# A change to a kernel

A Trainium2 kernel in raw Bass. Each change is traced through the code before it is run; then its result is given, and at the end why.

## The inputs

From the reference program:

~~~python
D_MODEL = 1024
BATCH = 1
SEQ = 512
DEPTH = 1
SGU_WIDTH = D_MODEL
SGU_GROUPS = 8
SGU_GROUP_DIM = SGU_WIDTH // SGU_GROUPS
CHUNK = 128
HEAD_DIM = 64
N_Q_HEADS = D_MODEL // HEAD_DIM
N_KV_HEADS = N_Q_HEADS // 4
Q_PER_KV = N_Q_HEADS // N_KV_HEADS
WINDOW = 128
BLOCK = 128
ROPE_DIM = HEAD_DIM // 4
ROPE_THETA = 500000.0
ATTN_WIDTH = N_Q_HEADS * HEAD_DIM
KV_WIDTH = N_KV_HEADS * HEAD_DIM
D_FF = 4 * D_MODEL
EPS = 1e-6
IN_SPLITS = (SGU_WIDTH, SGU_WIDTH, ATTN_WIDTH, KV_WIDTH, KV_WIDTH, D_MODEL, D_MODEL)
IN_WIDTH = sum(IN_SPLITS)
kernel_name = "hybrid_gated_sgu_swa_sink_block"
_drawn_inputs = setup_inputs
def setup_inputs(seed: int = 0) -> dict:
    key = jax.random.key(seed)
    ks = jax.random.split(key, 20)
    f32 = jnp.float32
    def nrm(k, shape, scale):
        return jax.random.normal(k, shape, dtype=f32) * scale
    def gain(k, shape):
        return 1.0 + 0.05 * jax.random.normal(k, shape, dtype=f32)
    x = jax.random.normal(ks[0], (BATCH, SEQ, D_MODEL), dtype=f32)
    offset = jax.random.randint(ks[1], (BATCH, 1), 0, 4096, dtype=jnp.int32)
    positions = offset + jnp.arange(SEQ, dtype=jnp.int32)[None, :]
    return {
        "x": x,
        "positions": positions,
        "w_in": nrm(ks[2], (DEPTH, D_MODEL, IN_WIDTH), D_MODEL ** -0.5),
        "ln_v_gain": gain(ks[3], (DEPTH, SGU_WIDTH)),
        "ln_v_bias": nrm(ks[4], (DEPTH, SGU_WIDTH), 0.02),
        "w_spatial": nrm(ks[5], (DEPTH, SGU_GROUPS, CHUNK, CHUNK), CHUNK ** -0.5),
        "b_spatial": gain(ks[6], (DEPTH, SGU_GROUPS, CHUNK)),
        "sinks": nrm(ks[7], (DEPTH, N_Q_HEADS), 0.5),
        "w_a": nrm(ks[8], (DEPTH, SGU_WIDTH, D_MODEL), SGU_WIDTH ** -0.5),
        "w_b": nrm(ks[9], (DEPTH, ATTN_WIDTH, D_MODEL), ATTN_WIDTH ** -0.5),
        "w_o": nrm(ks[10], (DEPTH, D_MODEL, D_MODEL), D_MODEL ** -0.5),
        "norm_mix_pre": gain(ks[11], (DEPTH, D_MODEL)),
        "norm_mix_post": gain(ks[12], (DEPTH, D_MODEL)),
        "w_ff_in": nrm(ks[13], (DEPTH, D_MODEL, D_FF), D_MODEL ** -0.5),
        "w_ff_out": nrm(ks[14], (DEPTH, D_FF, D_MODEL), D_FF ** -0.5),
        "norm_ff_pre": gain(ks[15], (DEPTH, D_MODEL)),
        "norm_ff_post": gain(ks[16], (DEPTH, D_MODEL)),
    }
def setup_inputs(seed=0):
    import zlib
    import numpy as np
    out = dict(_drawn_inputs(seed))
    spreads = {}
    factors = {'ln_v_gain': 2.96, 'ln_v_bias': 7.304, 'sinks': 8.0}
    for name, (base, spread) in spreads.items():
        noise = np.random.default_rng([zlib.crc32(name.encode()), seed]).standard_normal(out[name].shape)
        drawn = base * np.exp(spread * noise) if base else spread * noise
        out[name] = __import__('jax').numpy.asarray(drawn.astype(out[name].dtype))
    for name, factor in factors.items():
        out[name] = (out[name] * factor).astype(out[name].dtype)
    return out
~~~

## The kernel

This version passes the check below. Parts that the changes do not touch are left out, as marked.

~~~python
from contextlib import ExitStack
import numpy as np
import concourse.bass as bass
from concourse import mybir
F32 = mybir.dt.float32
F32R = mybir.dt.float32r
I32 = mybir.dt.int32
ACT = mybir.ActivationFunctionType
ALU = mybir.AluOpType
P = 128
D = 1024
S = 512
TT = S // P
KT = D // P
HD = 64
NQ = D // HD
NKV = NQ // 4
QPK = NQ // NKV
NH = NQ + 2 * NKV
ROT = HD // 4 // 2
GROUPS = 8
FF = 4 * D
IN_W = 3 * D + 2 * NKV * HD + 2 * D
EPS = 1e-6
SCRATCH = 1024
ROOT_MEAN = D ** -0.5
NEG = -1e30
WARM_UP = 40
SLOTS = 4
UNIT = KT * P
COL = 512
C_U, C_V, C_Q = 0, D, 2 * D
C_KV = C_Q + D
C_GATES = C_KV + 2 * NKV * HD
U_QKV = 0
U_SIDE = U_QKV + 12
SIDE = 3 * KT
U_VSGU = U_SIDE + SIDE
U_WB = U_VSGU + 8
U_WA = U_WB + 8
U_WO = U_WA + 8
U_FF = U_WO + 8
CHUNKS = 4
FF_UNITS = FF // P // CHUNKS
PAIRS = FF_UNITS // 2
PRODUCTS = ["P1", "P5", "P6", "P7", "P4", "P3", "P2"]
ITEMS = FF_UNITS + 2 * len(PRODUCTS)
UNITS = U_FF + CHUNKS * ITEMS
LEFT = {"P1": 0, "P2": 1, "P4": 2, "P5": 3, "P6": 4, "P7": 5, "P3": 6}
ROTATING = ["P1", "P6", "P4", "P2"]
SUMS = ["T1a", "T1b", "T3a", "T2a", "T2b", "T3b", "T4a", "T4b"]
def item(c, n):
    return c * ITEMS + n
def product_item(c, name, h):
    return item(c, FF_UNITS + 2 * PRODUCTS.index(name) + h)
def up_slot(m):
    n = m % FF_UNITS
    return n if n < SLOTS else n % 2
def up_loads(m):
    return U_FF // SLOTS + sum(up_slot(x) == up_slot(m) for x in range(m + 1))
def ff_unit(m):
    return item(m // FF_UNITS, m % FF_UNITS)
def _pe_counts():
    unit_done, bank_done, n = {}, {}, 0
    def columns(first, units):
        nonlocal n
        for u in range(first, first + units):
            n += 1
            unit_done[u] = bank_done[u, 0] = n
    def rows(first, units, inside=SLOTS):
        nonlocal n
        last = first + units - 1
        for u in range(first, min(first + inside, last)):
            n += 1
            unit_done[u] = n
        if inside < units:
            for t in range(TT - 1):
                n += 1
                bank_done[last, t] = n
            for u in range(first + inside, last + 1):
                n += 1
                unit_done[u] = n
            bank_done[last, TT - 1] = n
        else:
            for t in range(TT):
                n += 1
                bank_done[last, t] = n
            unit_done[last] = n
    for b in range(3):
        rows(U_QKV + b * SLOTS, SLOTS)
    columns(U_SIDE, SIDE)
    for b in range(2):
        rows(U_VSGU + b * SLOTS, SLOTS)
    columns(U_WB, KT)
    columns(U_WA, KT)
    rows(U_WO, SLOTS)
    rows(U_WO + SLOTS, SLOTS, inside=0)
    for c in range(CHUNKS):
        columns(U_FF + item(c, 0), FF_UNITS)
        for name in PRODUCTS:
            u = U_FF + product_item(c, name, 0)
            if (c, name) != (CHUNKS - 1, PRODUCTS[-1]):
                n += 1
                unit_done[u] = n
            for p in range(2):
                n += 1
                bank_done[u + 1, p] = n
            unit_done[u + 1] = n
    return unit_done, bank_done
UNIT_DONE, BANK_DONE = _pe_counts()
BLOCK_COUNTS = SLOTS - 1 + TT
A_SIDE = 2 * TT
A_VSGU = A_SIDE + SIDE
A_WO = A_VSGU + 2 * TT
A_FF = A_WO + TT
V_KV = 0
V_WB = V_KV + TT
V_WA = V_WB + KT
V_WO = V_WA + KT
V_FF = V_WO + TT
Q_MIX = TT - 1
T_QK = TT
T_FF = T_QK + KT + NKV
SIDE_AHEAD = 4
STEPS = TT * NKV
SLOT_COUNT = STEPS + 2
SIDE_K_STEPS = (SIDE - SIDE_AHEAD) * KT
WO_ORDER = {
# ... lines 129 to 135 left out
def _before(kind, other):
    order = WO_ORDER["act"]
    return [sum(k == other for k, _ in order[:order.index((kind, t))]) for t in range(TT)]
SQX_BEFORE, SQ_BEFORE = _before("sq", "sqx"), _before("sqx", "sq")
def k_steps_until(slot):
    light, heavy, drain = 7, 10, 6
    if slot >= STEPS:
        return SIDE_K_STEPS - (SLOT_COUNT - 1 - slot) * drain
    return light * min(slot + 1, NKV) + heavy * max(slot + 1 - NKV, 0)
def side_finished(slot):
    before = k_steps_until(slot - 1) // KT if slot else 0
    return range(SIDE_AHEAD + before, SIDE_AHEAD + k_steps_until(slot) // KT)
def mix_groups_after(unit):
    return {3: [0, 1], 4: [2, 3], 5: [4, 5], 6: [6, 7]}.get(unit, [])
def _two_pi_parts():
    rest, parts = 2 * np.pi, []
    for low in (-9, -21, -33):
        part = np.floor(rest * 2.0 ** -low) * 2.0 ** low
        parts.append(float(part))
        rest -= part
    return parts + [float(np.float32(rest))]
TWO_PI = _two_pi_parts()
ROUND = 1.5 * 2.0 ** 23
PI32 = 3.1415925
INV_FREQ = [float(np.float32(500000.0 ** (-2 * i / (2 * ROT)))) for i in range(ROT)]
def hybrid_block(nc, x, positions, w_in, ln_v_gain, ln_v_bias, w_spatial, b_spatial, sinks, w_a, w_b,
# ... lines 162 to 165 left out
    def rows(w):
        return w[0].rearrange("(k p) n -> p k n", p=P)
    w_in_v, w_a_v, w_b_v, w_o_v = rows(w_in), rows(w_a), rows(w_b), rows(w_o)
    w_ff_in_v, w_ff_out_v = rows(w_ff_in), rows(w_ff_out)
    with ExitStack() as ctx:
        def sem(name):
            return ctx.enter_context(nc.semaphore(name))
        def keep(name, shape, dt=F32):
            return ctx.enter_context(nc.sbuf_tensor(name, shape, dt))
        w_hi = keep("w_hi", [P, SLOTS, UNIT], F32R)
        w_lo = keep("w_lo", [P, SLOTS, UNIT], F32R)
        actB_hi = keep("actB_hi", [P, KT, S], F32R)
        actB_lo = keep("actB_lo", [P, KT, S], F32R)
        def group(stack, spec):
            return [stack.enter_context(nc.sbuf_tensor(n, s, d)) for n, s, d in spec]
# ... lines 181 to 184 left out
        ctx.enter_context(nc.sbuf_tensor("region_a", [P, 2 * KT * S], F32))
        w_raw = keep("w_raw", [P, SLOTS, UNIT])
# ... lines 187 to 244 left out
        ctx.enter_context(nc.sbuf_tensor("region_b", [P, 26624], F32))
        acc = ctx.enter_context(nc.psum_tensor("acc", [P, 4, COL], F32))
        aux = ctx.enter_context(nc.psum_tensor("aux", [P, 4, COL], F32))
# ... lines 248 to 255 left out
        w_loaded = [sem(f"w_loaded{j}") for j in range(SLOTS)]
        stored = sem("stored")
        hi_made, lo_made = sem("hi_made"), sem("lo_made")
        pe_done, acc_to_act, acc_to_dve = sem("pe_done"), sem("acc_to_act"), sem("acc_to_dve")
# ... lines 260 to 273 left out
        pT_masked = sem("pT_masked")
        o_done, o_part_made, o_sum_made = sem("o_done"), sem("o_part_made"), sem("o_sum_made")
        o_hi_made, o_lo_made = sem("o_hi_made"), sem("o_lo_made")
        sig_made, u_made, ln_summed = sem("sig_made"), sem("u_made"), sem("ln_summed")
        ws_turned, ws_copied = sem("ws_turned"), sem("ws_copied")
        ln_var, v_normed = sem("ln_var"), sem("v_normed")
        mix_done, a_made, a_hi, a_lo = sem("mix_done"), sem("a_made"), sem("a_hi"), sem("a_lo")
        merged, merged_hi, merged_lo = sem("merged"), sem("merged_hi"), sem("merged_lo")
        x1_made = sem("x1_made")
        down_loaded = [sem(f"down_loaded{j}") for j in range(PAIRS)]
        relu_made, sq_made, s_made, t_made = sem("relu_made"), sem("sq_made"), sem("s_made"), sem("t_made")
        op_hi_made, op_lo_made = sem("op_hi_made"), sem("op_lo_made")
        taken, merge_step = sem("taken"), sem("merge_step")
        ff_ready, ff_squared, gained, y_made = sem("ff_ready"), sem("ff_squared"), sem("gained"), sem("y_made")
        dve_step, act_step, pool_step = sem("dve_step"), sem("act_step"), sem("pool_step")
        q_pair = (actA_hi, actA_lo)
        t_raw = w_raw[:, 2:4].rearrange("p a (j n) -> p (a j) n", n=COL)
        def right_raw(name, h):
            pairs = slice(2 * h, 2 * h + 2)
            if name in ("P5", "P6", "P4"):
                return t_raw[:, pairs]
            row, col = {"P1": (0, 0), "P7": (0, 1), "P2": (1, 0), "P3": (1, 1)}[name]
            return down_raw[:, pairs, row, col * COL:(col + 1) * COL]
        block = ctx.enter_context(nc.Block())
        def stationary(ring, j):
            return ring[:, j].rearrange("p (k n) -> p k n", k=KT)
        def moving(ring, j):
            return ring[:, j].rearrange("p (k n) -> p k n", n=COL)
        @block.sync
        def _(sp):
            def slot_free(u):
                sp.wait_ge(lo_made, u - SLOTS + 1)
            def load_columns(j, w, col):
                sp.dma_start(stationary(w_raw, j), w[:, 0:KT, col]).then_inc(w_loaded[j], 16)
            def load_rows(j, w, k, col):
                sp.dma_start(moving(w_raw, j), w[:, k:k + 2, col]).then_inc(w_loaded[j], 16)
            def load_x(t):
                sp.dma_start(x0[:, t], x_v[:, t]).then_inc(x_in[t], 16)
# ... lines 312 to 339 left out
            sp.dma_start(ln_b[:], ln_v_bias[0:1, :].to_broadcast([P, D])).then_inc(sgu_in, 16)
            sp.dma_start(b_s[:], b_spatial[0:1].to_broadcast([P, GROUPS, P])).then_inc(sgu_in, 16)
            with sp.Fori(0, 2) as i:
                for j in range(SLOTS):
                    slot_free(i * SLOTS + (U_WB + j))
                    load_columns(j, w_b_v, bass.ds(i * (SLOTS * P) + j * P, P))
            with sp.Fori(0, 2) as i:
                for j in range(SLOTS):
                    slot_free(i * SLOTS + (U_WA + j))
                    load_columns(j, w_a_v, bass.ds(i * (SLOTS * P) + j * P, P))
            sp.wait_ge(a_made, GROUPS)
            sp.dma_start(x1[:], x_v[:, :, :]).then_inc(x_again, 16)
            sp.dma_start(g_mix_post[:], norm_mix_post[0:1, :].to_broadcast([P, D])).then_inc(wo_in, 16)
            sp.dma_start(g_ff_pre[:], norm_ff_pre[0:1, :].to_broadcast([P, D])).then_inc(wo_in, 16)
            with sp.Fori(0, 2) as b:
                for j in range(SLOTS):
                    slot_free(b * SLOTS + (U_WO + j))
                    load_rows(j, w_o_v, 2 * j, bass.ds(b * COL, COL))
            def load_up(m):
                c, n = divmod(m, FF_UNITS)
                if n >= SLOTS:
                    sp.wait_ge(lo_made, U_FF + ff_unit(m - 4 if n < 6 else m - 2) + 1)
                elif c == 0:
                    slot_free(U_FF + m)
                elif n < 2:
                    sp.wait_ge(lo_made, U_FF + ff_unit(c * FF_UNITS - 2 + n) + 1)
                else:
                    sp.wait_ge(lo_made, U_FF + product_item(c - 1, "P4", n - 2) + 1)
                load_columns(up_slot(m), w_ff_in_v, slice(m * P, (m + 1) * P))
            def load_down(c, j):
                if c:
                    sp.wait_ge(lo_made, U_FF + item(c, 0))
                elif j >= 2:
                    sp.wait_ge(turned, T_FF + TT)
                k = c * FF_UNITS + 2 * j
                sp.dma_start(down_raw[:, j], w_ff_out_v[:, k:k + 2, :]).then_inc(down_loaded[j], 16)
            for c in range(CHUNKS):
                for n in range(6):
                    load_up(c * FF_UNITS + n)
                if c == 0:
                    sp.wait_ge(a_lo, GROUPS)
                load_down(c, 0)
                load_down(c, 1)
                load_up(c * FF_UNITS + 6)
                load_down(c, 2)
                load_up(c * FF_UNITS + 7)
                load_down(c, 3)
                if c == 0:
                    sp.wait_ge(pe_done, UNIT_DONE[U_FF - 1])
                    sp.dma_start(g_ff_post[:], norm_ff_post[0:1, :].to_broadcast([P, D])).then_inc(g_ff_in, 16)
            for n, t in enumerate((2, 3)):
                sp.wait_ge(y_made, n + 1)
                sp.dma_start(out_v[:, t], x1[:, t]).then_inc(stored, 16)
            for n, (t, h) in enumerate(((0, 1), (0, 0), (1, 1), (1, 0))):
                cols = slice(h * COL, (h + 1) * COL)
                sp.wait_ge(y_made, 2 + n + 1)
# ... lines 396 to 398 left out
        def _(pool):
            steps = [0]
            def after(ins):
                steps[0] += 1
                ins.then_inc(pool_step, 1)
                pool.wait_ge(pool_step, steps[0])
            after(nc.gpsimd.memset(neg_half[:], -0.5))
            after(nc.gpsimd.memset(ident[:], 0.0))
            nc.gpsimd.affine_select(out=ident[:], in_=ident[:], compare_op=ALU.not_equal, fill=1.0, base=0,
                                    pattern=[[-1, P]], channel_multiplier=1).then_inc(pool_consts, 1)
            def power(norm, t, signal):
                nc.gpsimd.tensor_tensor(rstd[:, norm, t:t + 1], var_eps[:, norm, t:t + 1], neg_half[:],
                                        ALU.pow).then_inc(signal, 1)
            def inv_sqrt(mean, norm, t, signal):
                after(nc.gpsimd.tensor_scalar(var_eps[:, norm, t:t + 1], mean, EPS, None, ALU.add))
                power(norm, t, signal)
            for t in range(TT):
                pool.wait_ge(ssq_act if t else ssq_dve, max(t, 1))
                inv_sqrt(ssq[:, 0, t:t + 1], 0, t, rstd_made)
            for i in range(ROT):
# ... lines 419 to 425 left out
            def part(pT, block):
                pattern, sign, op = ([[0, QPK], [-1, P]], 1, ALU.is_gt) if block == 0 else (
                    [[0, QPK], [1, P]], -1, ALU.is_ge)
                return nc.gpsimd.affine_select(out=pT[:, block].rearrange("p (h q) -> p h q", q=P),
                                               in_=pT[:, 1].rearrange("p (h q) -> p h q", q=P), compare_op=op,
                                               fill=0.0, base=0, pattern=pattern, channel_multiplier=sign)
            for s in range(NKV, STEPS):
                pool.wait_ge(pT_hi_made, s + 1)
                after(part(pT_hi, 0))
                pool.wait_ge(pT_lo_made, s + 1)
                part(pT_hi, 1)
                part(pT_lo, 0).then_inc(pT_masked, 1)
                pool.wait_ge(pT_masked, 2 * (s - NKV) + 1)
                part(pT_lo, 1).then_inc(pT_masked, 1)
            pool.wait_ge(ws_copied, 2)
            nc.gpsimd.affine_select(out=w_mix[:], in_=w_mix[:], compare_op=ALU.is_ge, fill=0.0, base=0,
                                    pattern=[[0, GROUPS], [1, P]], channel_multiplier=-1).then_inc(w_mix_made, 1)
            for t in range(TT):
                pool.wait_ge(ln_var, t + 1)
                inv_sqrt(ln_mv[:, t, 1:2], 1, t, rstd_made)
            def halves(part, norm, t, signal):
                after(nc.gpsimd.tensor_tensor(var_eps[:, norm, t:t + 1], ssq_eps[:, part // 4, t:t + 1],
                                              ssq[:, part + 1, t:t + 1], ALU.add))
                power(norm, t, signal)
            def first_half(part, counted):
                pool.wait_ge(ssq_act, counted)
                after(nc.gpsimd.tensor_scalar(ssq_eps[:, part // 4], ssq[:, part], EPS, None, ALU.add))
            first_half(1, Q_MIX + TT)
            for kind, t in WO_ORDER["pool"]:
                if kind == "mix":
                    pool.wait_ge(ssq_act, Q_MIX + TT + t + 1)
                    halves(1, 2, t, rstd_mix)
                else:
                    pool.wait_ge(ssq_x1, t + 1)
                    inv_sqrt(ssq[:, 3, t:t + 1], 3, t, rstd_x1)
            for first, n in ((2, 0), (0, 4)):
                pair = slice(first, first + 2)
                pool.wait_ge(ff_squared, n + 2)
                after(nc.gpsimd.tensor_scalar(ssq_eps[:, 1, pair], ssq[:, 5, pair], EPS, None, ALU.add))
                for p in range(2):
                    t = first + p
                    pool.wait_ge(ff_squared, n + 3 + p)
                    after(nc.gpsimd.tensor_tensor(var_eps[:, 4, t:t + 1], ssq_eps[:, 1, t:t + 1],
                                                  ssq[:, 4, t:t + 1], ALU.add))
                    power(4, t, rstd_ff)
        @block.scalar
        def _(act):
            def round_unit(j, loads, used):
                act.wait_ge(w_loaded[j], loads)
                if used is not None:
                    act.wait_ge(pe_done, used)
                nc.scalar.activation(w_hi[:, j], w_raw[:, j], ACT.Copy).then_inc(hi_made, 1)
            def hi_of(u):
                round_unit(u % SLOTS, 16 * (u // SLOTS + 1), UNIT_DONE[u - SLOTS] if u >= SLOTS else None)
            def hi_after(i, u, per=SLOTS):
                counts = UNIT_DONE[u + per] - UNIT_DONE[u]
                round_unit(u % SLOTS, i * (16 * per // SLOTS) + 16 * (u // SLOTS + 2), i * counts + UNIT_DONE[u])
            act.dma_start(pos_i[:], pos_v, allow_slow_non_contiguous=True).then_inc(consts_in, 16)
            act.dma_start(sink_b[:], sinks[0:1, :].to_broadcast([P, NQ])).then_inc(consts_in, 16)
            def turned_tile(t):
                p = 2 * (t % 2)
                return aux[:, p:p + 2].rearrange("p a (k s) -> p (a k) s", s=P)
            def turn_hi(base, t, hi):
                act.wait_ge(turned, base + t + 1)
                nc.scalar.activation(hi[:, :, t * P:(t + 1) * P], turned_tile(t), ACT.Copy).then_inc(turned_hi, 1)
            def square(t):
                act.wait_ge(x_in[t], 16)
                if t > 1:
                    act.wait_ge(ssq_act, t - 1)
                nc.scalar.activation(probs[:].rearrange("p h k -> p (h k)"), x0[:, t], ACT.Square, scale=ROOT_MEAN,
                                     accum_out=ssq[:, 0, t:t + 1]).then_inc(ssq_act, 1)
# ... lines 497 to 510 left out
            def q_out(b, t):
                act.wait_ge(pe_done, BANK_DONE[(b + 1) * SLOTS - 1, t])
                nc.scalar.activation(qk[:, t, b * 8:(b + 1) * 8, :], acc[:, t].rearrange("p (h d) -> p h d", d=HD),
                                     ACT.Copy, scale=HD ** -0.5).then_inc(acc_to_act, 1)
# ... lines 515 to 529 left out
            def side_out(n):
                act.wait_ge(pe_done, UNIT_DONE[U_SIDE + n])
                dst = gates[:, n] if n < 2 * KT else u_sb[:, n - 2 * KT]
                nc.scalar.activation(dst, acc[:, n % 2], ACT.Copy).then_inc(acc_to_act, 1)
                hi_of(U_SIDE + n + SLOTS)
# ... lines 535 to 599 left out
            for n in range(KT):
                hi_of(U_WB + n + SLOTS)
                for g in mix_groups_after(n):
                    act.wait_ge(a_made, g + 1)
                    nc.scalar.activation(actB_hi[:, g], u_sb[:, g], ACT.Copy).then_inc(a_hi, 1)
            with act.Fori(0, 2) as i:
                for j in range(SLOTS):
                    act.wait_ge(merged, i * SLOTS + (j + 1))
                    nc.scalar.activation(actA_hi[:, bass.ds(i * SLOTS + j, 1)].rearrange("p k s -> p (k s)"),
                                         gates[:, bass.ds(i * SLOTS + j, 1)].rearrange("p k s -> p (k s)"),
                                         ACT.Copy).then_inc(merged_hi, 1)
                    hi_after(i, U_WA + j)
            for j in range(SLOTS):
                if j == SLOTS - 1:
                    for t in range(TT):
                        act.wait_ge(pe_done, BANK_DONE[U_WO + SLOTS - 1, t])
                        nc.scalar.activation(mix[:, t, 0:COL], acc[:, t], ACT.Copy).then_inc(acc_to_act, 1)
                hi_of(U_WO + SLOTS + j)
            def mix_square(part, t, src, signal):
                if part:
                    act.wait_ge(*part)
                nc.scalar.activation(junk_wo[:, 0:src.shape[1]], src, ACT.Square, scale=ROOT_MEAN,
                                     accum_out=ssq[:, t[0], t[1]:t[1] + 1]).then_inc(signal, 1)
# ... lines 623 to 626 left out
            for kind, t in WO_ORDER["act"]:
                if kind == "sq":
                    act.wait_ge(pe_done, BANK_DONE[U_FF - 1, t])
                    if t:
                        act.wait_ge(ssq_x1, min(t, SQX_BEFORE[t]))
                    mix_square((ssq_act, Q_MIX + TT + t), (2, t), acc[:, t], ssq_act)
                elif kind == "sqx":
                    act.wait_ge(x1_made, t + 1)
                    act.wait_ge(ssq_act, Q_MIX + TT + SQ_BEFORE[t])
                    mix_square((ssq_x1, t) if t else None, (3, t), x1[:, t], ssq_x1)
                elif kind == "turn":
                    turn_hi(T_FF, t, actB_hi)
                else:
                    hi_of(U_FF + t)
            def hi_up(m):
                j = up_slot(m)
                act.wait_ge(w_loaded[j], 16 * up_loads(m))
                r = ff_unit(m)
                act.wait_ge(pe_done, UNIT_DONE[U_FF + r - SLOTS])
                nc.scalar.activation(w_hi[:, r % SLOTS], w_raw[:, j], ACT.Copy).then_inc(hi_made, 1)
            def hi_down(c, name, h):
                if name == "P1":
                    act.wait_ge(down_loaded[2 * h], 16 * (c + 1))
                    act.wait_ge(down_loaded[2 * h + 1], 16 * (c + 1))
                elif name in ("P5", "P6", "P7", "P4"):
                    made = {"P5": "T1", "P6": "T2", "P7": "T3", "P4": "T4"}[name] + "ab"[h]
                    act.wait_ge(t_made, c * len(SUMS) + SUMS.index(made) + 1)
                r = product_item(c, name, h)
                act.wait_ge(pe_done, UNIT_DONE[U_FF + r - SLOTS])
                nc.scalar.activation(moving(w_hi, r % SLOTS), right_raw(name, h), ACT.Copy).then_inc(hi_made, 1)
            def hi_ahead(r):
                c, n = divmod(r + SLOTS, ITEMS)
                if c == CHUNKS:
                    return
                if n < FF_UNITS:
                    hi_up(c * FF_UNITS + n)
                else:
                    k, h = divmod(n - FF_UNITS, 2)
                    hi_down(c, PRODUCTS[k], h)
            def ff_square(n, src, half, t):
                act.wait_ge(ff_ready, n + 1)
                if n:
                    act.wait_ge(ff_squared, n)
                nc.scalar.activation(ff_act[:, 0], src, ACT.Square, scale=ROOT_MEAN,
                                     accum_out=ssq[:, 4 + half, t:t + 1]).then_inc(ff_squared, 1)
            for c in range(CHUNKS):
                for n in range(FF_UNITS):
                    m, j = c * FF_UNITS + n, n // 2
                    act.wait_ge(pe_done, UNIT_DONE[U_FF + item(c, n)])
                    if m >= 4:
                        act.wait_ge(op_lo_made, 3 * ((m - 4) // 2 + 1))
# ... lines 678 to 681 left out
                    if n % 2 == 0:
                        nc.scalar.activation(op_hi[:, j, 0], ff_act[:, m % 4, 0:2 * P],
                                             ACT.Copy).then_inc(op_hi_made, 1)
                    else:
                        nc.scalar.activation(op_hi[:, j, 1:3].rearrange("p a s -> p (a s)"), ff_act[:, m % 4],
                                             ACT.Copy).then_inc(op_hi_made, 1)
                        act.wait_ge(s_made, 4 * (c * PAIRS + j + 1))
                        nc.scalar.activation(op_hi[:, j, 3:7].rearrange("p a s -> p (a s)"),
                                             s_raw[:].rearrange("p a s -> p (a s)"),
                                             ACT.Copy).then_inc(op_hi_made, 1)
                for name in PRODUCTS:
                    hi_ahead(product_item(c, name, 0))
                    if c == 0 and name in ROTATING:
                        dst = {"P1": sum1, "P6": sum6, "P4": sum4, "P2": sum2}[name]
                        for p in range(2):
                            act.wait_ge(pe_done, BANK_DONE[U_FF + product_item(c, name, 1), p])
                            nc.scalar.activation(dst[:, p], acc[:, p], ACT.Copy).then_inc(taken, 1)
                    hi_ahead(product_item(c, name, 1))
                    if c == CHUNKS - 1 and name == "P3":
# ... lines 701 to 709 left out
        def _(dve):
            steps = [0]
            def after(ins):
                steps[0] += 1
                ins.then_inc(dve_step, 1)
                dve.wait_ge(dve_step, steps[0])
            def lo_of(u, j):
                dve.wait_ge(hi_made, u + 1)
                nc.vector.tensor_tensor(w_lo[:, j], w_raw[:, j], w_hi[:, j].bitcast(F32),
                                        ALU.subtract).then_inc(lo_made, 1)
            def turned_tile(t):
                p = 2 * (t % 2)
                return aux[:, p:p + 2].rearrange("p a (k s) -> p (a k) s", s=P)
            def turn_lo(base, t, hi, lo):
                dve.wait_ge(turned_hi, base + t + 1)
                at = (slice(None), slice(None), slice(t * P, (t + 1) * P))
                nc.vector.tensor_tensor(lo[at], turned_tile(t), hi[at].bitcast(F32), ALU.subtract).then_inc(turned_lo, 1)
# ... lines 727 to 729 left out
            def norm(t):
                dve.wait_ge(rstd_made, t + 1)
                nc.vector.scalar_tensor_tensor(x0[:, t], x0[:, t], rstd[:, 0, t:t + 1], g_pre[:], ALU.mult,
                                               ALU.mult).then_inc(normed, 1)
# ... lines 734 to 746 left out
            def stt(o, a, s, b, op0=ALU.mult, op1=ALU.add):
                after(nc.vector.scalar_tensor_tensor(o, a, s, b, op0, op1))
            def ts(o, a, s1, s2, op0, op1=ALU.bypass):
                if s2 is None:
                    after(nc.vector.tensor_scalar(o, a, s1, None, op0))
                else:
                    after(nc.vector.tensor_scalar(o, a, s1, s2, op0, op1))
# ... lines 754 to 884 left out
            def layer_norm(t):
                dve.wait_ge(ln_var, t + 1)
                after(nc.vector.scalar_tensor_tensor(v_sgu[:, t], v_sgu[:, t], ln_mv[:, t, 0:1], ln_g[:],
                                                     ALU.subtract, ALU.mult))
                dve.wait_ge(rstd_made, TT + t + 1)
                nc.vector.scalar_tensor_tensor(v_sgu[:, t], v_sgu[:, t], rstd[:, 1, t:t + 1], ln_b[:],
                                               ALU.mult, ALU.add).then_inc(v_normed, 1)
# ... lines 892 to 913 left out
            with dve.Fori(0, 2) as i:
                for j in range(SLOTS):
# ... lines 916 to 922 left out
                    nc.vector.tensor_tensor(actA_lo[:, dst].rearrange("p k s -> p (k s)"), at(0),
                                            actA_hi[:, dst].rearrange("p k s -> p (k s)").bitcast(F32),
                                            ALU.subtract).then_inc(merged_lo, 1)
                    lo_of(i * SLOTS + (U_WA + SLOTS + j), j)
            for j in range(SLOTS):
# ... lines 928 to 934 left out
            for kind, t in WO_ORDER["dve"]:
# ... lines 936 to 939 left out
                elif kind == "x1":
# ... lines 941 to 944 left out
                    nc.vector.scalar_tensor_tensor(x1[:, t], mix[:, t], rstd[:, 2, t:t + 1], x1[:, t], ALU.mult,
                                                   ALU.add).then_inc(x1_made, 1)
                elif kind == "norm":
                    dve.wait_ge(rstd_x1, t + 1)
# ... lines 949 to 951 left out
                elif kind == "turn":
                    turn_lo(T_FF, t, actB_hi, actB_lo)
                else:
                    lo_of(U_FF + t, t)
            def lo_ahead(r):
                r += SLOTS
                c, n = divmod(r, ITEMS)
                if c == CHUNKS:
                    return
                dve.wait_ge(hi_made, U_FF + r + 1)
                if n < FF_UNITS:
                    m = c * FF_UNITS + n
                    nc.vector.tensor_tensor(w_lo[:, r % SLOTS], w_raw[:, up_slot(m)],
                                            w_hi[:, r % SLOTS].bitcast(F32), ALU.subtract).then_inc(lo_made, 1)
                else:
                    k, h = divmod(n - FF_UNITS, 2)
                    nc.vector.tensor_tensor(moving(w_lo, r % SLOTS), right_raw(PRODUCTS[k], h),
                                            moving(w_hi, r % SLOTS).bitcast(F32), ALU.subtract).then_inc(lo_made, 1)
            def weight_sum(c, name):
                h = "ab".index(name[2])
                pairs = slice(2 * h, 2 * h + 2)
                t = t_raw[:, pairs]
                b11, b12 = down_raw[:, pairs, 0, 0:COL], down_raw[:, pairs, 0, COL:D]
                b21, b22 = down_raw[:, pairs, 1, 0:COL], down_raw[:, pairs, 1, COL:D]
                o, x, y = {"T1": (t, b12, b11), "T3": (b12, b22, b12), "T2": (t, b22, t), "T4": (t, t, b21)}[name[:2]]
                if name[:2] == "T1":
                    dve.wait_ge(down_loaded[2 * h], 16 * (c + 1))
                    dve.wait_ge(down_loaded[2 * h + 1], 16 * (c + 1))
                if name[:2] in ("T2", "T4"):
                    made = {"T2": "T1", "T4": "T2"}[name[:2]] + name[2]
                    dve.wait_ge(t_made, c * len(SUMS) + SUMS.index(made) + 1)
                nc.vector.tensor_tensor(o, x, y, ALU.subtract).then_inc(t_made, 1)
            merges = [0]
            def merge(o, a, b, op=ALU.add, signal=None):
                ins = nc.vector.tensor_tensor(o, a, b, op)
                if signal is not None:
                    ins.then_inc(signal, 1)
                else:
                    merges[0] += 1
                    ins.then_inc(merge_step, 1)
            def merged_so_far():
                dve.wait_ge(merge_step, merges[0])
            for c in range(CHUNKS):
                last = c == CHUNKS - 1
                for n in range(FF_UNITS):
# ... lines 997 to 1002 left out
                    if n % 2 == 0:
                        if m >= 2:
                            dve.wait_ge(op_hi_made, 3 * (c * PAIRS + j))
                        nc.vector.tensor_tensor(s_raw[:, 2], f[:, 0:2 * P], f[:, 2 * P:S],
                                                ALU.subtract).then_inc(s_made, 1)
                        if n == 2:
                            weight_sum(c, "T1a")
# ... lines 1010 to 1043 left out
                def bank_done(name, p):
                    dve.wait_ge(pe_done, BANK_DONE[U_FF + product_item(c, name, 1), p])
                def gain(n, src, half, t):
                    cols = slice(half * COL, (half + 1) * COL)
                    dve.wait_ge(ff_ready, n + 1)
                    nc.vector.tensor_tensor(down_raw[:, t, 0, cols], src, g_ff_post[:, cols],
                                            ALU.mult).then_inc(gained, 1)
# ... lines 1051 to 1119 left out
        def _(pe):
            def product(o, a, b, first, last):
                (a_hi, a_lo), (b_hi, b_lo) = a, b
                nc.tensor.matmul(o, a_hi, b_hi, start=first, stop=False)
                nc.tensor.matmul(o, a_hi, b_lo, start=False, stop=False)
                return nc.tensor.matmul(o, a_lo, b_hi, start=False, stop=last)
            def columns_unit(j, acts, bank, ks=range(KT)):
                hi, lo = stationary(w_hi, j), stationary(w_lo, j)
                for k in ks:
                    m = product(acc[:, bank], (hi[:, k], lo[:, k]), (acts[0][:, k], acts[1][:, k]),
                                k == 0, k == KT - 1)
                return m
            def rows_step(j, acts, k0, t, first, last):
                hi, lo = moving(w_hi, j), moving(w_lo, j)
                for q in range(2):
                    at = (slice(None), k0 + q, slice(t * P, (t + 1) * P))
                    m = product(acc[:, t], (acts[0][at], acts[1][at]), (hi[:, q], lo[:, q]),
                                first and q == 0, last and q == 1)
                return m
            def rows_block(acts, first_unit, units=SLOTS, bank_free=None, acts_ready=None):
                for n in range(units):
                    pe.wait_ge(lo_made, first_unit + (n + 1))
                    if acts_ready:
                        acts_ready(n)
                    for t in range(TT):
                        if n == 0 and bank_free:
                            bank_free(t)
                        m = rows_step(n % SLOTS, acts, 2 * n, t, n == 0, n == units - 1)
                        if n == units - 1 or t == TT - 1:
                            m.then_inc(pe_done, 1)
            actA, actB = (actA_hi, actA_lo), (actB_hi, actB_lo)
            def turn_tile(base, tile, t):
                pe.wait_ge(normed, (TT if base else 0) + t + 1)
                if t >= 2:
                    pe.wait_ge(turned_lo, base + t - 1)
                for k in range(KT):
                    m = nc.tensor.transpose(aux[:, 2 * (t % 2) + k // 4, (k % 4) * P:(k % 4 + 1) * P],
                                            tile[:, t, k * P:(k + 1) * P], ident[:])
                m.then_inc(turned, 1)
# ... lines 1159 to 1179 left out
            def side_k(n, k):
                if k == 0:
                    pe.wait_ge(lo_made, U_SIDE + n + 1)
                    if n < 2:
                        pe.wait_ge(acc_to_dve, V_KV + n + 1)
                    else:
                        pe.wait_ge(acc_to_act, A_SIDE + n - 1)
                m = columns_unit(n % SLOTS, actB, n % 2, [k])
                if k == KT - 1:
                    m.then_inc(pe_done, 1)
# ... lines 1190 to 1218 left out
            def turn_probs(s):
                pe.wait_ge(p_normed, s + 1)
                if s >= 2:
                    pe.wait_ge(pT_lo_made, s - 1)
                for h in range(QPK):
                    m = nc.tensor.transpose(aux[:, 2 + s % 2, P * h:P * h + P], probs[:, h, P:2 * P], ident[:])
                m.then_inc(pT_done, 1)
# ... lines 1226 to 1253 left out
            def vsgu_banks(t):
                if t < 2:
                    pe.wait_ge(acc_to_act, A_VSGU - 1 + t)
                else:
                    pe.wait_ge(o_sum_made, STEPS - 3 + t)
# ... lines 1259 to 1294 left out
            def half_unit(j, tokens):
                for k in range(KT):
                    hi, lo = stationary(w_hi, j)[:, k], stationary(w_lo, j)[:, k]
                    m = product(acc[:, j, tokens], (hi, lo), (actB_hi[:, k, tokens], actB_lo[:, k, tokens]),
                                k == 0, k == KT - 1)
                return m
# ... lines 1301 to 1310 left out
            for j in range(SLOTS):
                pe.wait_ge(lo_made, U_FF + j + 1)
                pe.wait_ge(acc_to_dve, V_WO + j + 1)
                pe.wait_ge(turned_lo, T_FF + 2)
# ... lines 1315 to 1317 left out
            for j in range(SLOTS):
                pe.wait_ge(turned_lo, T_FF + TT)
                half_unit(j, slice(2 * P, S)).then_inc(pe_done, 1)
            BANKS = {"P1": acc[:, 0:2], "P6": acc[:, 0:2], "P4": acc[:, 0:2], "P2": acc[:, 0:2],
                     "P5": acc[:, 2:4], "P7": aux[:, 0:2], "P3": aux[:, 2:4]}
            def bank_free(c, name, p):
                if name in ROTATING:
                    n = 2 * ROTATING.index(name) + p
                    if n < 2:
                        pe.wait_ge(relu_made, (c + 1) * FF_UNITS - 1 + p)
                    elif name == "P2" and c == CHUNKS - 1:
                        pe.wait_ge(ff_ready, 3 + p)
                    else:
                        pe.wait_ge(taken, 8 * c + n - 1)
                elif c == 0 and name == "P5":
                    pe.wait_ge(relu_made, FF_UNITS - 1 + p)
            def item_product(c, name, h, p):
                r = product_item(c, name, h)
                resident = name not in ROTATING
                for jj in range(2):
                    j = 2 * h + jj
                    at = (slice(None), j, LEFT[name], slice(p * P, (p + 1) * P))
                    hi, lo = moving(w_hi, r % SLOTS)[:, jj], moving(w_lo, r % SLOTS)[:, jj]
                    m = product(BANKS[name][:, p], (op_hi[at], op_lo[at]), (hi, lo),
                                j == 0 and (not resident or c == 0),
                                j == PAIRS - 1 and (not resident or c == CHUNKS - 1))
                return m
            def operands(c, name, h):
                pe.wait_ge(lo_made, U_FF + product_item(c, name, h) + 1)
                pe.wait_ge(op_lo_made, 3 * (c * PAIRS + 2 * h + 1) + {"P1": 1, "P4": 2, "P2": 2}.get(name, 3))
            for c in range(CHUNKS):
                for n in range(FF_UNITS if c else FF_UNITS - SLOTS):
                    if c == 0:
                        n += SLOTS
                    pe.wait_ge(lo_made, U_FF + item(c, n) + 1)
                    if c == 0:
                        pe.wait_ge(relu_made, n - 3)
                    elif n < 2:
                        pe.wait_ge(taken, 8 * c - 1 + n)
                    else:
                        pe.wait_ge(relu_made, c * FF_UNITS + n - 1)
                    m = columns_unit(item(c, n) % SLOTS, actB, n % (4 if c == 0 else 2))
                    m.then_inc(pe_done, 1)
                for name in PRODUCTS:
                    if (c, name) == (CHUNKS - 1, PRODUCTS[-1]):
                        for p in range(2):
                            bank_free(c, name, p)
                            for h in range(2):
                                if p == 0:
                                    operands(c, name, h)
                                m = item_product(c, name, h, p)
                            m.then_inc(pe_done, 1)
                        continue
                    for h in range(2):
                        operands(c, name, h)
                        for p in range(2):
# ... lines 1374 to 1376 left out
                            if h or p:
                                m.then_inc(pe_done, 1)
INPUTS = ["x", "positions", "w_in", "ln_v_gain", "ln_v_bias", "w_spatial", "b_spatial", "sinks", "w_a", "w_b",
          "w_o", "norm_mix_pre", "norm_mix_post", "w_ff_in", "w_ff_out", "norm_ff_pre", "norm_ff_post"]
def kernel(**inputs):
# ... lines 1382 to 1385 left out
    for name in INPUTS:
        a = np.ascontiguousarray(inputs[name])
        arrays[f"in_{name}"] = a
        args.append(nc.dram_tensor(f"in_{name}", a.shape, mybir.dt.from_np(a.dtype), kind="ExternalInput").ap())
    result = nc.dram_tensor("out", (1, S, D), F32, kind="ExternalOutput").ap()
# ... lines 1391 to 1394 left out
~~~

## The check

Each version is built for the chip and then run in the instruction-level simulator with its race detector on. The run must end, and the outputs must be finite and agree with the reference within bounds. A version can fail by a data race, a semaphore race, a deadlock, NaN or inf, wrong values, a read of memory that it has not written, or a refusal by the build. The simulator fills memory that was never written with NaN and refuses most reads of bytes that still belong to an earlier tile. The race detector takes semaphore waits and drains, with what follows from them, as order. Queue order serves between TensorE's matmuls and transposes, except in the row-tile case below; on another engine it does not order a compute instruction's write after an earlier compute instruction's read, whatever the distance. It also counts as data races, when nothing orders them, two engines on one PSUM bank and 32-partition quadrant, reads included; two matmuls from different row tiles of one tiling mode into one bank and quadrant; and two Pool instructions in which different Q7 cores both read or both write the same 16 partitions, the cores being counted from each operand's start partition. A wait on an engine's compute instruction covers its earlier compute instructions. Most reads of SBUF or PSUM bytes last written under another tensor's name are refused, padding included.

## Change 1, to the kernel above

~~~diff
--- before.py
+++ after.py
@@ -22,7 +22,7 @@
 FF = 4 * D
 IN_W = 3 * D + 2 * NKV * HD + 2 * D
 EPS = 1e-6
-SCRATCH = 1024
+SCRATCH = 4096
 ROOT_MEAN = D ** -0.5
 NEG = -1e30
 WARM_UP = 40
@@ -53,11 +53,12 @@
     return c * ITEMS + n
 def product_item(c, name, h):
     return item(c, FF_UNITS + 2 * PRODUCTS.index(name) + h)
-def up_slot(m):
-    n = m % FF_UNITS
-    return n if n < SLOTS else n % 2
-def up_loads(m):
-    return U_FF // SLOTS + sum(up_slot(x) == up_slot(m) for x in range(m + 1))
+def halves_made(r):
+    c, n = divmod(r, ITEMS)
+    return U_FF + SLOTS + c * 2 * len(PRODUCTS) + max(n - FF_UNITS + 1, 0)
+def slot_use(m):
+    r = ff_unit(m)
+    return 16 * sum(ff_unit(x) % SLOTS == r % SLOTS for x in range(SLOTS, m + 1))
 def ff_unit(m):
     return item(m // FF_UNITS, m % FF_UNITS)
 def _pe_counts():
@@ -280,6 +281,9 @@
         mix_done, a_made, a_hi, a_lo = sem("mix_done"), sem("a_made"), sem("a_hi"), sem("a_lo")
         merged, merged_hi, merged_lo = sem("merged"), sem("merged_hi"), sem("merged_lo")
         x1_made = sem("x1_made")
+        up_hi = [sem(f"up_hi{j}") for j in range(SLOTS)]
+        up_lo = [sem(f"up_lo{j}") for j in range(SLOTS)]
+        neg_made = sem("neg_made")
         down_loaded = [sem(f"down_loaded{j}") for j in range(PAIRS)]
         relu_made, sq_made, s_made, t_made = sem("relu_made"), sem("sq_made"), sem("s_made"), sem("t_made")
         op_hi_made, op_lo_made = sem("op_hi_made"), sem("op_lo_made")
@@ -355,35 +359,21 @@
                 for j in range(SLOTS):
                     slot_free(b * SLOTS + (U_WO + j))
                     load_rows(j, w_o_v, 2 * j, bass.ds(b * COL, COL))
-            def load_up(m):
-                c, n = divmod(m, FF_UNITS)
-                if n >= SLOTS:
-                    sp.wait_ge(lo_made, U_FF + ff_unit(m - 4 if n < 6 else m - 2) + 1)
-                elif c == 0:
-                    slot_free(U_FF + m)
-                elif n < 2:
-                    sp.wait_ge(lo_made, U_FF + ff_unit(c * FF_UNITS - 2 + n) + 1)
-                else:
-                    sp.wait_ge(lo_made, U_FF + product_item(c - 1, "P4", n - 2) + 1)
-                load_columns(up_slot(m), w_ff_in_v, slice(m * P, (m + 1) * P))
             def load_down(c, j):
                 if c:
-                    sp.wait_ge(lo_made, U_FF + item(c, 0))
+                    sp.wait_ge(lo_made, halves_made(item(c, 0) - 1))
+                    sp.wait_ge(pe_done, UNIT_DONE[U_FF + item(c, j // 2)])
                 elif j >= 2:
                     sp.wait_ge(turned, T_FF + TT)
                 k = c * FF_UNITS + 2 * j
                 sp.dma_start(down_raw[:, j], w_ff_out_v[:, k:k + 2, :]).then_inc(down_loaded[j], 16)
+            for m in range(SLOTS):
+                slot_free(U_FF + m)
+                load_columns(m, w_ff_in_v, slice(m * P, (m + 1) * P))
+            sp.wait_ge(a_lo, GROUPS)
             for c in range(CHUNKS):
-                for n in range(6):
-                    load_up(c * FF_UNITS + n)
-                if c == 0:
-                    sp.wait_ge(a_lo, GROUPS)
-                load_down(c, 0)
-                load_down(c, 1)
-                load_up(c * FF_UNITS + 6)
-                load_down(c, 2)
-                load_up(c * FF_UNITS + 7)
-                load_down(c, 3)
+                for j in range(PAIRS):
+                    load_down(c, j)
                 if c == 0:
                     sp.wait_ge(pe_done, UNIT_DONE[U_FF - 1])
                     sp.dma_start(g_ff_post[:], norm_ff_post[0:1, :].to_broadcast([P, D])).then_inc(g_ff_in, 16)
@@ -458,6 +448,22 @@
                 else:
                     pool.wait_ge(ssq_x1, t + 1)
                     inv_sqrt(ssq[:, 3, t:t + 1], 3, t, rstd_x1)
+            def up_columns(m):
+                return w_ff_in_v[:, 0:KT, m * P:(m + 1) * P]
+            def load_hi(m):
+                r = ff_unit(m)
+                pool.wait_ge(pe_done, UNIT_DONE[U_FF + r - SLOTS])
+                nc.gpsimd.dma_start(stationary(w_hi, r % SLOTS), up_columns(m)).then_inc(up_hi[r % SLOTS], 16)
+            def add_lo(m):
+                r = ff_unit(m)
+                pool.wait_ge(neg_made, m - SLOTS + 1)
+                nc.gpsimd.dma_start(stationary(w_lo, r % SLOTS), up_columns(m),
+                                    accum_op=ALU.add).then_inc(up_lo[r % SLOTS], 16)
+            load_hi(SLOTS)
+            for m in range(SLOTS, FF // P):
+                if m + 1 < FF // P:
+                    load_hi(m + 1)
+                add_lo(m)
             for first, n in ((2, 0), (0, 4)):
                 pair = slice(first, first + 2)
                 pool.wait_ge(ff_squared, n + 2)
@@ -638,12 +644,10 @@
                     turn_hi(T_FF, t, actB_hi)
                 else:
                     hi_of(U_FF + t)
-            def hi_up(m):
-                j = up_slot(m)
-                act.wait_ge(w_loaded[j], 16 * up_loads(m))
-                r = ff_unit(m)
-                act.wait_ge(pe_done, UNIT_DONE[U_FF + r - SLOTS])
-                nc.scalar.activation(w_hi[:, r % SLOTS], w_raw[:, j], ACT.Copy).then_inc(hi_made, 1)
+            def negate_up(m):
+                j = ff_unit(m) % SLOTS
+                act.wait_ge(up_hi[j], slot_use(m))
+                nc.scalar.activation(w_lo[:, j], w_hi[:, j].bitcast(F32), ACT.Copy, scale=-1.0).then_inc(neg_made, 1)
             def hi_down(c, name, h):
                 if name == "P1":
                     act.wait_ge(down_loaded[2 * h], 16 * (c + 1))
@@ -659,7 +663,7 @@
                 if c == CHUNKS:
                     return
                 if n < FF_UNITS:
-                    hi_up(c * FF_UNITS + n)
+                    negate_up(c * FF_UNITS + n)
                 else:
                     k, h = divmod(n - FF_UNITS, 2)
                     hi_down(c, PRODUCTS[k], h)
@@ -958,15 +962,12 @@
                 c, n = divmod(r, ITEMS)
                 if c == CHUNKS:
                     return
-                dve.wait_ge(hi_made, U_FF + r + 1)
                 if n < FF_UNITS:
-                    m = c * FF_UNITS + n
-                    nc.vector.tensor_tensor(w_lo[:, r % SLOTS], w_raw[:, up_slot(m)],
-                                            w_hi[:, r % SLOTS].bitcast(F32), ALU.subtract).then_inc(lo_made, 1)
-                else:
-                    k, h = divmod(n - FF_UNITS, 2)
-                    nc.vector.tensor_tensor(moving(w_lo, r % SLOTS), right_raw(PRODUCTS[k], h),
-                                            moving(w_hi, r % SLOTS).bitcast(F32), ALU.subtract).then_inc(lo_made, 1)
+                    return
+                dve.wait_ge(hi_made, halves_made(r))
+                k, h = divmod(n - FF_UNITS, 2)
+                nc.vector.tensor_tensor(moving(w_lo, r % SLOTS), right_raw(PRODUCTS[k], h),
+                                        moving(w_hi, r % SLOTS).bitcast(F32), ALU.subtract).then_inc(lo_made, 1)
             def weight_sum(c, name):
                 h = "ab".index(name[2])
                 pairs = slice(2 * h, 2 * h + 2)
@@ -1343,13 +1344,13 @@
                                 j == PAIRS - 1 and (not resident or c == CHUNKS - 1))
                 return m
             def operands(c, name, h):
-                pe.wait_ge(lo_made, U_FF + product_item(c, name, h) + 1)
+                pe.wait_ge(lo_made, halves_made(product_item(c, name, h)))
                 pe.wait_ge(op_lo_made, 3 * (c * PAIRS + 2 * h + 1) + {"P1": 1, "P4": 2, "P2": 2}.get(name, 3))
             for c in range(CHUNKS):
                 for n in range(FF_UNITS if c else FF_UNITS - SLOTS):
                     if c == 0:
                         n += SLOTS
-                    pe.wait_ge(lo_made, U_FF + item(c, n) + 1)
+                    pe.wait_ge(up_lo[item(c, n) % SLOTS], slot_use(c * FF_UNITS + n))
                     if c == 0:
                         pe.wait_ge(relu_made, n - 3)
                     elif n < 2:
~~~

### Trace

1. The diff, hunk by hunk.
- `SCRATCH` goes from 1024 to 4096; its use lies in lines left out.
- `up_slot` and `up_loads` go; `halves_made(r)` and `slot_use(m)` come.
- New semaphores: `up_hi[4]`, `up_lo[4]`, `neg_made`.
- Sync: `load_up` goes; four up units still load into `w_raw`; `load_down` has new waits on `lo_made` and `pe_done`.
- Pool: `load_hi` fills `w_hi` by DMA, `add_lo` accumulates into `w_lo`; a loop covers m = 4..31.
- Scalar: `hi_up` becomes `negate_up` (`w_lo` = -`w_hi`), called from `hi_ahead`.
- Vector: `lo_ahead` returns for up units; its wait uses `halves_made`.
- Tensor: `operands` waits on `halves_made`; up units wait on `up_lo`.

2. Constants. U_FF = 12 + 24 + 8 + 8 + 8 + 8 = 68. FF_UNITS = 32/4 = 8, ITEMS = 8 + 14 = 22. `ff_unit(4..7)` = 4..7; `ff_unit(8)` = `item(1, 0)` = 22.

3. `halves_made`. The old rounding still counts units 0..71, so `hi_made` and `lo_made` reach 72 = U_FF + SLOTS. For item 8 (P1, h 0) the function gives 72 + 0 + 1 = 73. For item 21 it gives 72 + 14 = 86; for chunk 1 item 30 it gives 72 + 14 + 1 = 87. Up items now raise neither count, since `lo_ahead` returns and `negate_up` signals `neg_made`. The counts agree.

4. `slot_use`. m = 4 is slot 0, count 16; m = 8 is r = 22, slot 2, and x = 6 and 8 give 32. Every later same-slot load waits for the PE to finish the preceding occupant, which itself comes after the earlier `up_lo` wait. So two DMAs never share one of these semaphores in flight, and the Trainium skill's DMA page's warning about that does not apply.

5. Operand legality. `w_hi` is F32R and the source F32, so the load casts. The Trainium skill's DMA page ties casting and accumulating DMAs to GpSimd issue, and both are issued there. Whether cast and accumulate may be combined in one DMA on an F32R destination, the Trainium skill does not say. This stays an open, smaller risk of a refusal.

6. Scratch and size. One up load is 128 partitions times 8 runs of 512 bytes, or 64 runs per engine. The SBUF total cannot be formed because many tensors are in lines left out.

7. Are `w_lo` and `w_hi` free when overwritten? `load_hi` waits `UNIT_DONE[U_FF + r - SLOTS]`, the PE's last read of the slot. `negate_up` follows through `act.wait_ge(up_hi[j], slot_use(m))`, so `w_lo` is covered by the same chain. `add_lo` waits `neg_made` at m - 3: 1 for m = 4. Closed.

8. Is `t_raw` (slots 2 and 3 of `w_raw`) still read when T1a writes it? In chunk 0 the PE passes `lo_made` waits up to 72 in its first half-unit loop before the second loop raises `pe_done`; relu follows that. The vector engine's wait for the relu result is in lines 997 to 1002, left out. In chunk c, `load_down` waits `halves_made(item(c,0) - 1)`, 86 for c = 1, so all products of the earlier chunk have been rounded before the new halves land, and T1 waits `down_loaded`. Closed for the printed part.

9. `load_down` for c = 0 loses the implied `lo_made` waits of `load_up(4)` to `load_up(7)`. The explicit waits `a_lo` and `turned` remain. The placement of `down_raw` is in lines left out, so this is not judged.

10. The Pool loop, run by hand. The order is `load_hi(4)`, then for each m: `load_hi(m + 1)`, then `add_lo(m)`. Pool's waits are blocking in its instruction stream. The PE counts first: three QKV blocks of 7 give 21, SIDE 45, VSGU 59, WB 67, WA 75, first WO block 82, second 89. So units 68..75 (items 0..7) finish at 90..97. Products take 3 each: P1 98 to 100, P5 to 103, P6 to 106, P7 to 109, P4 to 112, P3 113 to 115.

11. First trips. `load_hi(4)` waits 90; `load_hi(5)` waits 91, then `add_lo(4)`. Units 68..71 need only the half-unit loops with old `w_raw` data, so these waits are met. m = 6: `load_hi(7)` waits `UNIT_DONE[71]` = 93, met, then `add_lo(6)`. The PE runs items 4, 5 and 6, and `pe_done` can reach 96.

12. Trip m = 7. The test `m + 1 < FF // P` is 8 < 32, so `load_hi(8)` comes first. r = 22, and `pool.wait_ge(pe_done, UNIT_DONE[U_FF + r - SLOTS])` asks for `UNIT_DONE[86]`: item 18, P3 with h = 0, count 113. Only afterwards is `add_lo(7)` issued.

13. Can the PE reach 113 without `add_lo(7)`? Item 7 begins with `pe.wait_ge(up_lo[item(c, n) % SLOTS], slot_use(c * FF_UNITS + n))`, which is `up_lo[3]` >= 16. The only increment of `up_lo[3]` up to there is `add_lo(7)`. Item 7 precedes the product loop in the PE's program, and `pe_done` is raised only by the PE. So the PE stands at 96 before item 7, while Pool waits for 113. That is a cycle of two waits, on every schedule.

14. Could another trip escape this? Within a chunk the next load waits on item n - 3, before item n, which is harmless. The same crossing recurs at m = 15 and 23, but m = 7 is met first. No other engine raises `up_lo`.

15. Other places, briefly. Sync's `pe_done` pacing on `item(c, j // 2)` needs items 0 and 1 of the chunk, whose loads do not depend on `down_raw`, so it adds no cycle. The g_ff_post load still follows `UNIT_DONE[U_FF - 1]` = 89.

16. Forecast. The look-ahead `load_hi(m + 1)` ahead of `add_lo(m)` crosses the chunk boundary, so Pool and the tensor engine should wait on each other for ever at m = 7. That is certain from printed lines; a refusal of the casting accumulate is only possible, and no earlier race is seen. A deadlock is expected.

Verdict before the run: it deadlocks (chance of passing: 2 in 100).

### Result

The version deadlocked.

~~~text
DeadlockException: Deadlock detected!
simulate(): machine quiescent with 11 timeline(s) still parked — deadlock:
  Core 0: PL waits for PE, PE waits for PL.
  The program has branches, so an instruction said to be still to come may never run.
  Core 0: PL is stuck at I-633 (DMACopy, kernel.py:456): pe_done (Sem118) is 96 and must be >= 113. PE I-6092 (Matmult, kernel.py:1126) would add 1, but comes 24 instructions after I-6068, where PE is stuck; 107 more instructions would add to it.
  Core 0: PE is stuck at I-6068 (EventSemaphore, just before kernel.py:1124): up_lo3 (Sem175) is 0 and must be >= 16. PL I-635 (DMACopy, kernel.py:460) would add 16, but comes 1 instruction after I-633, where PL is stuck; 6 more instructions would add to it.
  Core 0: SP is stuck at I-379 (EventSemaphore, just before kernel.py:369): lo_made (Sem117) is 75 and must be >= 86. DVE I-3050 (TensorTensor, kernel.py:969) would add 1, but comes 1 instruction after I-3048, where DVE is stuck; 52 more instructions would add to it.
  Core 0: ACT is stuck at I-1533 (EventSe
~~~

## Trying a fix

Steps 12 and 13 found this fault. At m = 7, PL holds at `pe_done` 96 of 113 in `load_hi(8)`, before `add_lo(7)`, and PE holds at `up_lo3` 0 of 16. Only the last unit of each chunk (7, 15, 23) needs its accumulate first.

~~~diff
--- before.py
+++ after.py
@@ -462,7 +462,9 @@
             load_hi(SLOTS)
             for m in range(SLOTS, FF // P):
-                if m + 1 < FF // P:
+                if (m + 1) % FF_UNITS:
                     load_hi(m + 1)
                 add_lo(m)
+                if (m + 1) % FF_UNITS == 0 and m + 1 < FF // P:
+                    load_hi(m + 1)
             for first, n in ((2, 0), (0, 4)):
                 pair = slice(first, first + 2)
~~~

`add_lo(7)` waits only for `neg_made` 4, so PE gets `up_lo3` 16 and can reach 113 for `load_hi(8)`; units 15 and 23 go likewise. Within a chunk the load waits for an item whose accumulate is already issued. The message shows no race or refusal, but the run never finished: the values of a casting accumulate into F32R, and the hidden placement of `down_raw`, remain the main risks. Chance of passing: 69 in 100.

The patched version passed the check.

The pass confirms that the Pool program now runs through 7, 15 and 23; it was not run on a chip. The patch cures the crossing, since the wait of the load ahead could never be met before that accumulate.

"The last unit of each chunk" is too wide: the last unit of the last chunk is 31, and no load follows it, so its accumulate needs no such place. "An item whose accumulate is already issued" is false of `load_hi(9)`, which waits for a product item, and of `load_hi(5)`, whose item 1 has none.

## Why change 1 failed

A blocked wait holds everything later in its engine's program. So a load that looks ahead may stand before an accumulate only if its wait can be met without that accumulate. The rule comes from the code.

Before the change, the scalar engine made the high half and the vector engine the low half. The scalar engine's wait for the product's count stood in its program behind its wait for the PE to finish item 7.

A chip would likely hang as well, since the Trainium skill's page on debugging hangs lists unsatisfiable semaphore waits as a cause.

The trace in hindsight. Steps 12 and 13 decided it, with the counts of step 10, and they hold when recounted.

Step 14's later crossings, m = 15 and 23, follow from the same arithmetic, but the failing run never reached them. Step 5's doubt about cast with accumulate is settled for the build and simulator by the patched version, which keeps that DMA; nothing is settled for the chip. Steps 6, 8 and 9 leaned partly on lines left out and said so; the patched version ran with the accesses of steps 8 and 9.

To carry over. When a wait is moved ahead of other instructions in one engine's program, compute the count that it needs, at chunk boundaries too, and check that the count can be reached without any instruction queued behind that wait.
